# Sliding-window attention in the first block: scaling of the probabilities by the inverse denominator moved from the vector engine to GpSimd, with new semaphore counters

A Trainium2 kernel in raw Bass, reviewed for correctness before it was run.

## The reference

~~~python
import math
import jax, jax.numpy as jnp
from jax import lax
import numpy as np
D_MODEL = 1024
BATCH = 1
SEQ = 1024
DEPTH = 1
MIX_WIDTH = D_MODEL
HG_HEADS = 4
HG_DK = 128
HG_DV = 128
HG_KEY_WIDTH = HG_HEADS * HG_DK
HG_VAL_WIDTH = HG_HEADS * HG_DV
HG_CHUNK = 64
ATT_HEADS = 8
ATT_KV_HEADS = 2
ATT_GROUP = ATT_HEADS // ATT_KV_HEADS
ATT_HD = 64
ATT_Q_WIDTH = ATT_HEADS * ATT_HD
ATT_KV_WIDTH = ATT_KV_HEADS * ATT_HD
WINDOW = 128
ATT_BLOCK = 128
HG_COLS = 2 * HG_KEY_WIDTH + 2 * HG_VAL_WIDTH
ATT_COLS = ATT_Q_WIDTH + 2 * ATT_KV_WIDTH
IN_COLS = HG_COLS + ATT_COLS
D_FF = 2816
CONV_W = 3
EPS = 1e-6
def rmsnorm(x, w, eps=EPS):
    xf = x.astype(jnp.float32)
    inv = lax.rsqrt(jnp.mean(xf * xf, axis=-1, keepdims=True) + eps)
    return (xf * inv * w.astype(jnp.float32)).astype(x.dtype)
def hgrn2_chunkwise(q, k, v, log_f):
    B, S, H, DK = q.shape
    DV = v.shape[-1]
    n = S // HG_CHUNK
    def to_chunks(a):
        return a.astype(jnp.float32).reshape(B, n, HG_CHUNK, H, a.shape[-1]).transpose(1, 0, 3, 2, 4)
    qc, kc, vc, gc = to_chunks(q), to_chunks(k), to_chunks(v), to_chunks(log_f)
    causal = jnp.tril(jnp.ones((HG_CHUNK, HG_CHUNK), dtype=bool))[:, :, None]
    def step(state, inp):
        qi, ki, vi, gi = inp
        b = jnp.cumsum(gi, axis=2)
        rel = b[:, :, :, None, :] - b[:, :, None, :, :]
        decay = jnp.exp(jnp.where(causal, rel, -jnp.inf))
        scores = jnp.einsum('bhtk,bhsk,bhtsk->bhts', qi, ki, decay)
        intra = jnp.einsum('bhts,bhsv->bhtv', scores, vi)
        inter = jnp.einsum('bhtk,bhkv->bhtv', qi * jnp.exp(b), state)
        b_last = b[:, :, -1:, :]
        new_state = state * jnp.exp(b_last)[:, :, 0, :, None] + jnp.einsum(
            'bhsk,bhsv->bhkv', ki * jnp.exp(b_last - b), vi)
        return new_state, intra + inter
    state0 = jnp.zeros((B, H, DK, DV), jnp.float32)
    _, out = lax.scan(step, state0, (qc, kc, vc, gc))
    return out.transpose(1, 0, 3, 2, 4).reshape(B, S, H, DV)
def sliding_window_attention_with_sinks(q, k, v, sinks):
    B, S = q.shape[0], q.shape[1]
    nb = S // ATT_BLOCK
    scale = 1.0 / math.sqrt(ATT_HD)
    qb = q.astype(jnp.float32).reshape(B, nb, ATT_BLOCK, ATT_KV_HEADS, ATT_GROUP, ATT_HD)
    def band_keys(a):
        ap = jnp.pad(a.astype(jnp.float32), ((0, 0), (ATT_BLOCK, 0), (0, 0), (0, 0)))
        ap = ap.reshape(B, nb + 1, ATT_BLOCK, ATT_KV_HEADS, ATT_HD)
        return jnp.concatenate([ap[:, :-1], ap[:, 1:]], axis=2)
    kb, vb = band_keys(k), band_keys(v)
    scores = jnp.einsum('bnqhgd,bnkhd->bnhgqk', qb, kb) * scale
    qi = jnp.arange(ATT_BLOCK)[:, None]
    kj = jnp.arange(2 * ATT_BLOCK)[None, :]
    dist = qi + ATT_BLOCK - kj
    band = (dist >= 0) & (dist < WINDOW)
    key_pos = jnp.arange(nb)[:, None] * ATT_BLOCK + jnp.arange(2 * ATT_BLOCK)[None, :] - ATT_BLOCK
    mask = band[None] & (key_pos >= 0)[:, None, :]
    scores = jnp.where(mask[None, :, None, None], scores, -jnp.inf)
    sink = sinks.astype(jnp.float32).reshape(ATT_KV_HEADS, ATT_GROUP)[None, None, :, :, None, None]
    m = jnp.maximum(jnp.max(scores, axis=-1, keepdims=True), sink)
    p = jnp.exp(scores - m)
    denom = jnp.sum(p, axis=-1, keepdims=True) + jnp.exp(sink - m)
    out = jnp.einsum('bnhgqk,bnkhd->bnqhgd', p / denom, vb)
    return out.reshape(B, S, ATT_HEADS * ATT_HD)
def causal_depthwise_conv(a, w, b):
    C = a.shape[-1]
    y = lax.conv_general_dilated(
        a, w[:, None, :].astype(a.dtype), window_strides=(1,), padding=[(CONV_W - 1, 0)],
        dimension_numbers=('NWC', 'WIO', 'NWC'), feature_group_count=C)
    return y + b.astype(a.dtype)
def first_inputs(seed: int = 0) -> dict:
    key = jax.random.key(seed)
    ks = jax.random.split(key, 16)
    f32 = jnp.float32
    nrm = lambda k, shape, s: jax.random.normal(k, shape, f32) * s
    return {
        "x": jax.random.normal(ks[0], (BATCH, SEQ, D_MODEL), f32),
        "norm_mix_w": 1.0 + nrm(ks[1], (DEPTH, D_MODEL), 0.02),
        "w_in": nrm(ks[2], (DEPTH, D_MODEL, IN_COLS), D_MODEL ** -0.5),
        "b_attn": nrm(ks[3], (DEPTH, ATT_COLS), 0.02),
        "lb_logits": nrm(ks[4], (DEPTH + 1, HG_KEY_WIDTH), 0.1),
        "hg_norm_w": 1.0 + nrm(ks[5], (DEPTH, HG_DV), 0.02),
        "sinks": nrm(ks[6], (DEPTH, ATT_HEADS), 0.5),
        "w_out": nrm(ks[7], (DEPTH, MIX_WIDTH, D_MODEL), MIX_WIDTH ** -0.5),
        "norm_ffn_w": 1.0 + nrm(ks[8], (DEPTH, D_MODEL), 0.02),
        "w_gate": nrm(ks[9], (DEPTH, D_MODEL, D_FF), D_MODEL ** -0.5),
        "w_up": nrm(ks[10], (DEPTH, D_MODEL, D_FF), D_MODEL ** -0.5),
        "conv_w": nrm(ks[11], (DEPTH, CONV_W, D_FF), CONV_W ** -0.5),
        "conv_b": nrm(ks[12], (DEPTH, D_FF), 0.02),
        "w_down": nrm(ks[13], (DEPTH, D_FF, D_MODEL), D_FF ** -0.5),
        "final_norm_w": 1.0 + nrm(ks[14], (D_MODEL,), 0.02),
    }
def first_block(x, norm_mix_w, w_in, b_attn, lb_logits, hg_norm_w, sinks, w_out,
              norm_ffn_w, w_gate, w_up, conv_w, conv_b, w_down, final_norm_w):
    B, S, _ = x.shape
    lb_all = jnp.cumsum(jax.nn.softmax(lb_logits.astype(jnp.float32), axis=0), axis=0)[:DEPTH]
    h = x
    for l in range(DEPTH):
        u = rmsnorm(h, norm_mix_w[l])
        proj = u @ w_in[l]
        hq, hf, hi, hg, att = jnp.split(
            proj, [HG_KEY_WIDTH, 2 * HG_KEY_WIDTH, 2 * HG_KEY_WIDTH + HG_VAL_WIDTH, HG_COLS], axis=-1)
        lb = lb_all[l]
        f = lb + (1.0 - lb) * jax.nn.sigmoid(hf.astype(jnp.float32))
        log_f = jnp.log(f).reshape(B, S, HG_HEADS, HG_DK)
        k_hg = (1.0 - f).reshape(B, S, HG_HEADS, HG_DK)
        q_hg = hq.astype(jnp.float32).reshape(B, S, HG_HEADS, HG_DK) * (HG_DK ** -0.5)
        v_hg = hi.reshape(B, S, HG_HEADS, HG_DV)
        o_hg = hgrn2_chunkwise(q_hg, k_hg, v_hg, log_f)
        o_hg = rmsnorm(o_hg, hg_norm_w[l]).reshape(B, S, HG_VAL_WIDTH)
        o_hg = (o_hg * jax.nn.silu(hg.astype(jnp.float32))).astype(h.dtype)
        att = att + b_attn[l]
        aq, ak, av = jnp.split(att, [ATT_Q_WIDTH, ATT_Q_WIDTH + ATT_KV_WIDTH], axis=-1)
        o_att = sliding_window_attention_with_sinks(
            aq.reshape(B, S, ATT_HEADS, ATT_HD),
            ak.reshape(B, S, ATT_KV_HEADS, ATT_HD),
            av.reshape(B, S, ATT_KV_HEADS, ATT_HD),
            sinks[l]).astype(h.dtype)
        mix = jnp.concatenate([o_hg, o_att], axis=-1)
        h = h + mix @ w_out[l]
        v = rmsnorm(h, norm_ffn_w[l])
        gate = causal_depthwise_conv(v @ w_gate[l], conv_w[l], conv_b[l])
        h = h + (jax.nn.silu(gate) * (v @ w_up[l])) @ w_down[l]
    return rmsnorm(h, final_norm_w)
POOL_WINDOWS = (2, 4, 8, 16)
N_POOL_GROUPS = len(POOL_WINDOWS)
POOL_GROUP_DIM = D_MODEL // 8
POOL_W = N_POOL_GROUPS * POOL_GROUP_DIM
FOX_HEADS = 8
FOX_HEAD_DIM = 64
FOX_W = FOX_HEADS * FOX_HEAD_DIM
Q_BLOCK = 128
OFF_POOL = 0
OFF_Q = OFF_POOL + POOL_W
OFF_K = OFF_Q + FOX_W
OFF_V = OFF_K + FOX_W
OFF_F = OFF_V + FOX_W
OFF_GP = OFF_F + FOX_HEADS
OFF_GF = OFF_GP + D_MODEL
IN_W = OFF_GF + D_MODEL
N_MEM = 256
X_HEADS = 4
X_HEAD_DIM = 128
X_W = X_HEADS * X_HEAD_DIM
CONV_WIDTH = 3
RMS_EPS = 1e-6
def rms_norm(x, g):
    xf = x.astype(jnp.float32)
    y = xf * lax.rsqrt(jnp.mean(xf * xf, axis=-1, keepdims=True) + RMS_EPS)
    return (y * g.astype(jnp.float32)).astype(x.dtype)
def shift_right(z, n):
    return jnp.pad(z, ((0, 0), (n, 0), (0, 0)))[:, : z.shape[1]]
def pool_mixer(u, pool_w, pool_scale):
    B, S, _ = u.shape
    uf = u.astype(jnp.float32)
    cs = jnp.cumsum(uf, axis=1)
    t = jnp.arange(S)
    outs = []
    for g, w in enumerate(POOL_WINDOWS):
        sl = slice(g * POOL_GROUP_DIM, (g + 1) * POOL_GROUP_DIM)
        csg = cs[..., sl]
        cnt = jnp.minimum(t + 1, w).astype(jnp.float32)[None, :, None]
        outs.append((csg - shift_right(csg, w)) / cnt - uf[..., sl])
    pooled = jnp.stack(outs, axis=2).astype(u.dtype)
    mixed = jnp.einsum("bsgc,gcd->bsgd", pooled, pool_w).reshape(B, S, POOL_W)
    return mixed * pool_scale
def fox_attention(q, k, v, log_f):
    B, S, H, Dh = q.shape
    nb = S // Q_BLOCK
    scale = 1.0 / math.sqrt(Dh)
    cT = jnp.cumsum(log_f.astype(jnp.float32), axis=1).transpose(0, 2, 1)
    qb = q.reshape(B, nb, Q_BLOCK, H, Dh).transpose(1, 0, 2, 3, 4)
    cb = cT.reshape(B, H, nb, Q_BLOCK).transpose(2, 0, 1, 3)
    kpos = jnp.arange(S)
    def one_block(args):
        qi, ci, bi = args
        s = jnp.einsum("bqhd,bkhd->bhqk", qi, k, preferred_element_type=jnp.float32) * scale
        s = s + ci[..., :, None] - cT[:, :, None, :]
        qpos = bi * Q_BLOCK + jnp.arange(Q_BLOCK)
        s = jnp.where(kpos[None, :] <= qpos[:, None], s, -jnp.inf)
        p = jax.nn.softmax(s, axis=-1)
        return jnp.einsum("bhqk,bkhd->bqhd", p.astype(v.dtype), v)
    out = lax.map(one_block, (qb, cb, jnp.arange(nb)))
    return out.transpose(1, 0, 2, 3, 4).reshape(B, S, H * Dh)
def mem_attention(h, mem_n, w_xq, w_xkv, w_xo):
    B, S, _ = h.shape
    M = mem_n.shape[1]
    q = (h @ w_xq).reshape(B, S, X_HEADS, X_HEAD_DIM)
    kv = mem_n @ w_xkv
    k = kv[..., :X_W].reshape(B, M, X_HEADS, X_HEAD_DIM)
    v = kv[..., X_W:].reshape(B, M, X_HEADS, X_HEAD_DIM)
    s = jnp.einsum("bqhd,bmhd->bhqm", q, k, preferred_element_type=jnp.float32) / math.sqrt(X_HEAD_DIM)
    p = jax.nn.softmax(s, axis=-1)
    o = jnp.einsum("bhqm,bmhd->bqhd", p.astype(v.dtype), v).reshape(B, S, X_W)
    return o @ w_xo
def conv_ffn(h, w_up, conv_w, conv_b, w_down):
    z = h @ w_up
    zc = conv_w[2] * z + conv_w[1] * shift_right(z, 1) + conv_w[0] * shift_right(z, 2) + conv_b
    g, u = zc[..., :D_FF], zc[..., D_FF:]
    return (jax.nn.gelu(g, approximate=True) * u) @ w_down
def second_inputs(seed: int = 0) -> dict:
    key = jax.random.key(seed)
    ks = jax.random.split(key, 32)
    L, D = DEPTH, D_MODEL
    f32 = jnp.float32
    def nrm(k, shape, fan_in):
        return jax.random.normal(k, shape, f32) * (fan_in ** -0.5)
    def gain(k):
        return 1.0 + 0.05 * jax.random.normal(k, (L, D), f32)
    b_forget = (jnp.linspace(1.0, 5.0, FOX_HEADS, dtype=f32)[None, :]
                + 0.1 * jax.random.normal(ks[5], (L, FOX_HEADS), f32))
    return {
        "x": jax.random.normal(ks[0], (BATCH, SEQ, D), f32),
        "mem": jax.random.normal(ks[1], (BATCH, N_MEM, D), f32),
        "mix_pre_g": gain(ks[2]),
        "mix_post_g": gain(ks[3]),
        "w_in": nrm(ks[4], (L, D, IN_W), D),
        "b_forget": b_forget,
        "pool_w": nrm(ks[6], (L, N_POOL_GROUPS, POOL_GROUP_DIM, POOL_GROUP_DIM), POOL_GROUP_DIM),
        "pool_scale": 1.0 + 0.1 * jax.random.normal(ks[7], (L, POOL_W), f32),
        "w_pool_br": nrm(ks[8], (L, POOL_W, D), POOL_W),
        "w_fox_br": nrm(ks[9], (L, FOX_W, D), FOX_W),
        "w_mix_out": nrm(ks[10], (L, D, D), D),
        "xa_pre_g": gain(ks[11]),
        "xa_post_g": gain(ks[12]),
        "mem_g": gain(ks[13]),
        "w_xq": nrm(ks[14], (L, D, X_W), D),
        "w_xkv": nrm(ks[15], (L, D, 2 * X_W), D),
        "w_xo": nrm(ks[16], (L, X_W, D), X_W),
        "ffn_pre_g": gain(ks[17]),
        "ffn_post_g": gain(ks[18]),
        "w_up": nrm(ks[19], (L, D, 2 * D_FF), D),
        "conv_w": nrm(ks[20], (L, CONV_WIDTH, 2 * D_FF), CONV_WIDTH),
        "conv_b": 0.01 * jax.random.normal(ks[21], (L, 2 * D_FF), f32),
        "w_down": nrm(ks[22], (L, D_FF, D), D_FF),
    }
def second_block(x, mem, mix_pre_g, mix_post_g, w_in, b_forget, pool_w, pool_scale,
              w_pool_br, w_fox_br, w_mix_out, xa_pre_g, xa_post_g, mem_g, w_xq, w_xkv,
              w_xo, ffn_pre_g, ffn_post_g, w_up, conv_w, conv_b, w_down):
    B, S, _ = x.shape
    for l in range(DEPTH):
        h = rms_norm(x, mix_pre_g[l])
        z = h @ w_in[l]
        u_pool = z[..., OFF_POOL:OFF_Q]
        q = z[..., OFF_Q:OFF_K].reshape(B, S, FOX_HEADS, FOX_HEAD_DIM)
        k = z[..., OFF_K:OFF_V].reshape(B, S, FOX_HEADS, FOX_HEAD_DIM)
        v = z[..., OFF_V:OFF_F].reshape(B, S, FOX_HEADS, FOX_HEAD_DIM)
        log_f = jax.nn.log_sigmoid((z[..., OFF_F:OFF_GP] + b_forget[l]).astype(jnp.float32))
        gate_pool = jax.nn.sigmoid(z[..., OFF_GP:OFF_GF])
        gate_fox = jax.nn.sigmoid(z[..., OFF_GF:])
        y_pool = pool_mixer(u_pool, pool_w[l], pool_scale[l]) @ w_pool_br[l]
        y_fox = fox_attention(q, k, v, log_f) @ w_fox_br[l]
        merged = gate_pool * y_pool + gate_fox * y_fox
        x = x + rms_norm(merged @ w_mix_out[l], mix_post_g[l])
        h = rms_norm(x, xa_pre_g[l])
        mem_n = rms_norm(mem, mem_g[l])
        x = x + rms_norm(mem_attention(h, mem_n, w_xq[l], w_xkv[l], w_xo[l]), xa_post_g[l])
        h = rms_norm(x, ffn_pre_g[l])
        x = x + rms_norm(conv_ffn(h, w_up[l], conv_w[l], conv_b[l], w_down[l]), ffn_post_g[l])
    return x
def setup_inputs(seed=0):
    out = dict(first_inputs(seed))
    for name, value in second_inputs(seed + 1).items():
        if name != "x":
            out[name + "_2"] = value
    return out
def reference(
    x, norm_mix_w, w_in, b_attn, lb_logits, hg_norm_w, sinks, w_out, norm_ffn_w, w_gate, w_up,
    conv_w, conv_b, w_down, final_norm_w, mem_2, mix_pre_g_2, mix_post_g_2, w_in_2, b_forget_2,
    pool_w_2, pool_scale_2, w_pool_br_2, w_fox_br_2, w_mix_out_2, xa_pre_g_2, xa_post_g_2,
    mem_g_2, w_xq_2, w_xkv_2, w_xo_2, ffn_pre_g_2, ffn_post_g_2, w_up_2, conv_w_2, conv_b_2,
    w_down_2,
):
    x = first_block(
        x, norm_mix_w, w_in, b_attn, lb_logits, hg_norm_w, sinks, w_out, norm_ffn_w, w_gate,
        w_up, conv_w, conv_b, w_down, final_norm_w,
    )
    return second_block(
        x, mem_2, mix_pre_g_2, mix_post_g_2, w_in_2, b_forget_2, pool_w_2, pool_scale_2,
        w_pool_br_2, w_fox_br_2, w_mix_out_2, xa_pre_g_2, xa_post_g_2, mem_g_2, w_xq_2, w_xkv_2,
        w_xo_2, ffn_pre_g_2, ffn_post_g_2, w_up_2, conv_w_2, conv_b_2, w_down_2,
    )
_drawn_inputs = setup_inputs
def setup_inputs(seed=0):
    import zlib
    import numpy as np
    out = dict(_drawn_inputs(seed))
    spreads = {}
    factors = {'b_attn': 3.208,
     'hg_norm_w': 4.715,
     'sinks': 8.0,
     'norm_ffn_w': 3.562,
     'conv_b': 4.933,
     'conv_b_2': 8.0}
    for name, (base, spread) in spreads.items():
        noise = np.random.default_rng([zlib.crc32(name.encode()), seed]).standard_normal(out[name].shape)
        drawn = base * np.exp(spread * noise) if base else spread * noise
        out[name] = __import__('jax').numpy.asarray(drawn.astype(out[name].dtype))
    for name, factor in factors.items():
        out[name] = (out[name] * factor).astype(out[name].dtype)
    return out
~~~

## The kernel before

This version passed the check below.

Parts that the change does not touch are left out, as marked.

~~~python
from contextlib import ExitStack
import concourse.bass as bass
from concourse import mybir
F32 = mybir.dt.float32
F32R = mybir.dt.float32r
BF16 = mybir.dt.bfloat16
I32 = mybir.dt.int32
U8 = mybir.dt.uint8
ALU = mybir.AluOpType
ACT = mybir.ActivationFunctionType
AX = mybir.AxisListType
P = 128
T = 1024
D = 1024
KT = D // P
HALF = 512
CH = 256
DFF = 2816
FG = DFF // CH
NBLK = T // P
MEM = 256
EPS = 1e-6
NEG = -1e30
HG = 4
LEVELS = 7
HG_SCALE = 128 ** -0.5
PARAM_ROWS = [
# ... lines 28 to 34 left out
PCOL = {}
# ... lines 36 to 40 left out
N_CONSTS = 28
N_PARAM_DMAS = sum(len(r) for r in PARAM_ROWS)
def weight_segments(a):
# ... lines 44 to 48 left out
    w_xq, w_xkv, w_xo = (tiles(a[n]) for n in ("w_xq_2", "w_xkv_2", "w_xo_2"))
    def cols(w, base, step, n=CH):
        return lambda i: w[:, :, bass.ds(i * step + base, n)]
    return {
# ... lines 53 to 86 left out
def program(nc, a, out):
# ... lines 88 to 101 left out
    with ExitStack() as ctx:
        def sb(name, shape, dt=F32):
            return ctx.enter_context(nc.sbuf_tensor(name, shape, dt))
        def sem(name):
            return ctx.enter_context(nc.semaphore(name))
        def dram(name, shape):
            return nc.dram_tensor(name, shape, F32, kind="Internal").ap()
# ... lines 109 to 121 left out
        SC = sb("SC", [P, 6144])
# ... lines 123 to 142 left out
        PS = ctx.enter_context(nc.psum_tensor("PS", [P, 8, HALF], F32))
# ... lines 144 to 173 left out
        released = {}
        def release(seg, pos, counter, first, each):
            released[seg, pos] = (counter, first, each)
        passed = {e.engine: sem(f"passed_{n}") for n, e in (("act", nc.scalar), ("dve", nc.vector), ("pool", nc.gpsimd), ("sp", nc.sync))}
# ... lines 178 to 190 left out
        class Stage:
# ... lines 192 to 198 left out
            def setup(self): pass
            def ready(self, k): return None
            def tensor(self, pe): pass
            def scalar(self, act): pass
# ... lines 203 to 209 left out
        def apart(e):
            e.sem_inc(passed[e.engine], 1)
        def half_tiles(pe, H, L, fs, k, n_k, h, banks, full=None):
            for f in fs:
                for j, (w, u) in enumerate(((H, UH), (H, UL), (L, UH))):
# ... lines 215 to 221 left out
        XN = XTf.rearrange("p (b n) -> p b n", b=NBLK)
        MN = sc(4 * T, 2 * T).rearrange("p (b n) -> p b n", b=2)
        PR = ULf[:, 7, half(1)]
        MJ = XN[:, 0, :]
        UM = tuple(t[:].rearrange("p a (b n) -> p (a b) n", n=MEM) for t in (aH, aL))
        mem_loaded = counter("attend_loaded1", 16)
        class Enter(Stage):
# ... lines 229 to 354 left out
            def vector(self, dve):
# ... lines 356 to 377 left out
                def scale(h):
                    dve.wait_ge(*self.rs(h + 1))
                    for b in (4 * h, 4 * h + 1):
                        dve.tensor_scalar(XN[:, b, :], XN[:, b, :], natural[:, 20 + b:21 + b], None, ALU.mult).then_inc(self.by_dve.sem, 1)
                def low(h):
                    for k in range(KT):
# ... lines 384 to 407 left out
                for b in range(2):
                    dve.tensor_scalar(MN[:, b, :], MN[:, b, :], natural[:, 28 + b:29 + b], None, ALU.mult).then_inc(self.by_dve.sem, 1)
                dve.wait_ge(*self.e(1))
                bound(dve.tensor_tensor(sm[:, 20:24], sm[:, 12:16], sm[:, 16:20], ALU.add), 4)
# ... lines 412 to 414 left out
        class HalfNorm:
            def __init__(self, phases, banks, y=None, residual=None, store=False, on_tensor=(), kept=False):
                self.kept = kept
                self.on_tensor, self.totals = on_tensor, [counter(name, (KT - 1) * (len(on_tensor) > 0)) for name in ("pooling_full", "pooling_hi")]
# ... lines 419 to 593 left out
        class Join(Stage):
            follows = True
            def __init__(self, name, first, segs, norm):
                self.first, self.segs, self.norm = first, segs, norm
                super().__init__(name)
# ... lines 599 to 604 left out
            def tile(self, pe, n):
# ... lines 606 to 611 left out
                if n == 0:
                    pe.wait_ge(*first.lo(1))
                    pe.wait_ge(*first.o_lo(HG - 1))
                if t == 0:
                    pe.wait_ge(*first.wo_lo(16 if h else 12))
                pe.wait_ge(*(self.free(n - 3) if n >= 4 else first.pt_done(16) if n >= 2 else first.mx(16)))
                H, L = weights(slot, KT)
                for k in range(KT):
# ... lines 620 to 622 left out
            def tensor(self, pe):
                for n in range(3, 2 * KT):
                    self.tile(pe, n)
            def scalar(self, act):
                norm = self.norm
                act.wait_ge(*self.first.wo_full(16))
                act.wait_ge(*self.first.lo(1))
                for h in range(2):
                    act.dma_start(XT[:, :, half(h)], xres.rearrange("(k p) t -> p k t", p=P)[:, :, half(h)]).then_inc(self.res[h].sem, 16)
# ... lines 632 to 657 left out
        class FFN(Stage):
            GROUPS = FG - 1
            CHUNKS = 2 * FG
            SLOTS = (2, 1, 0)
            RING = 6
            BANK = (2, 3, 0, 1, 6, 7, 4, 5)
            BASE = (4096, 0)
            SHARED = {"tap": "hgrn_fk", "c1": "hgrn_lnf", "c2": "hgrn_scan", "gate": "hgrn_ex", "prod": "hgrn_mr", "utap": "hgrn_dd", "u1": "hgrn_pl",
# ... lines 666 to 669 left out
            UNITS = (1, 5, 6, 3, 7, 2, 4)
            SUMS = (5, 6, 3, 7)
            FIRST_TWO = ((0, 1), (0, 2), (1, 1), (0, 5), (0, 6), (1, 5), (0, 7), (0, 3), (0, 4), (1, 6), (1, 3), (1, 7), (1, 2), (1, 4))
            BLOCK = {1: 2, 6: 2, 7: 2, 4: 2, 5: 1, 3: 1, 2: 0}
# ... lines 674 to 780 left out
            def head(self, pe):
                for h in range(2):
                    for slot, full in ((0, self.g_full), (1, self.u_full)):
# ... lines 784 to 787 left out
                        H, L = weights(slot, KT)
# ... lines 789 to 793 left out
            def product_of(self, pe, c, p):
# ... lines 795 to 810 left out
                H, L = self.operand(WH, c, j), self.operand(WL, c, j)
# ... lines 812 to 816 left out
            def part(self, pe, n, m):
                slot = self.SLOTS[n % 3]
                H, L = weights(slot, 2)
# ... lines 820 to 1009 left out
            def vector(self, dve):
# ... lines 1011 to 1061 left out
                def multiply(g, f):
# ... lines 1063 to 1067 left out
                    dve.tensor_tensor(self.g[f], self.up[f] if self.second else self.tokens_of(1, f), self.g[f], ALU.mult).then_inc(self.prod.sem, 1)
                def ups(g, c=None):
                    if self.second:
                        for f in self.halves(g):
# ... lines 1072 to 1189 left out
            def sync(self, sp):
# ... lines 1191 to 1269 left out
                sp.wait_ge(*self.rows_ready(self.CHUNKS))
            def gpsimd(self, pool):
                def units(c):
                    order = self.unit_order(c)
# ... lines 1274 to 1319 left out
        class First(Stage):
            follows = True
            CHUNKS = (("v", 0, "in1_v_mk", 0), ("mk", 0, "in1_v_mk", 1), ("mk", 1, "mem", 0), ("mv", 0, "mem", 1), ("mv", 1, "mem_g", 0),
                      ("g", 0, "mem_g", 1), ("f", 1, "in1_fq2", 0), ("q", 1, "in1_fq2", 1), ("v", 1, "in1_vg2", 0), ("g", 1, "in1_vg2", 1),
                      ("a", 0, "in1_a", 0), ("a", 1, "in1_a", 1), ("kv", 0, "in1_kv", 0))
            AHEAD = 8
            STEPS = 9
            HEADS_AT = (9, 11, 13)
# ... lines 1328 to 1333 left out
            def setup(self):
# ... lines 1335 to 1357 left out
                self.o_stored, self.o_loaded = s("o_stored"), s("o_loaded")
                def x(j):
                    return XTf[:, j * T:(j + 1) * T]
                self.q, self.v, self.b, self.k, self.KE, self.KET, self.o = (x(j) for j in range(7))
                self.E = [x(7), sc(T, T)]
                self.M = [sc(5 * T, T), sc(2 * T, T)]
                self.ST, self.Q0, self.S = sc(0, T), sc(3 * T, T), sc(4 * T, T)
                self.F = self.E[1]
                self.R = self.S
                self.ends = sm[:, 0:NBLK]
                self.g, self.f = aHf[:, 0, :], aHf[:, 1, :]
                self.level = [PS[:, 4, :], PS[:, 5, :]]
                self.w_loaded = [c("attend_loaded0", 64), c("attend_loaded1", 64)]
                self.wV_loaded, self.o_hi, self.o_lo = s("wV_loaded"), s("o_hi"), s("o_lo")
                self.s_full, self.m_ready, self.e_done = c("attend_s_full", 16), c("attend_m_ready", 16), c("attend_exp_done", 16)
                self.mx, self.inv, self.p_ready = c("attend_mx", 16), c("attend_inv", 32), c("attend_den", 32)
                self.pt_full, self.pt_done = c("attend_pt_full", 16), c("attend_pt_copied", 16)
                self.wo_full, self.wo_hi, self.wo_lo = c("attend_o_full", 16), c("turnheads_hi", 16), c("turnheads_free", 16)
                self.es = c("join_res1", 16)
                self.wQ = [self.b, self.k, self.q, self.v]
                self.wK = [self.KE, self.KET]
                self.wV = self.E[0]
                self.wP = [self.E[1], self.M[1], self.ST]
                self.wPT = [[sc((3 + j) * T + i * HALF, HALF) for i in range(2)] for j in range(2)]
            def first_tiles(self, pe):
                for h in range(2):
                    for pos in range(2):
                        if h == 0:
                            pe.wait_ge(w_ready[pos], use("in1_fq", pos, 0) + 2)
                        H, L = weights(pos, KT)
                        for k in range(KT):
                            if pos == 0:
                                pe.wait_ge(*self.enter.lo[h](max(k + 1, 4) if h else k + 1))
                            half_tiles(pe, H, L, (0, 1), k, KT, h, (4 * pos + h, 4 * pos + 2 + h), self.h_full if h else None)
                            if h == 0:
                                self.enter.between(pe, pos, k)
            def products(self, pe):
                n = 0
                for what, _, seg, pos in self.CHUNKS:
                    slot = segments[seg][1][pos][0]
                    pe.wait_ge(w_ready[slot], use(seg, pos, 0) + 2)
                    H, L = weights(slot, KT)
                    for part in range(self.parts(what)):
                        pe.wait_ge(*(self.q_done(n - 1) if n >= 2 else self.h_done(1)))
                        bank = PS[:, n % 2, :]
                        tokens, width, c0, u = (), CH, 0, (UH, UL)
                        if what == "v":
                            tokens = (2 * part, 2 * part + 1)
# ... lines 1406 to 1452 left out
            def head_step(self, pe, h, p):
# ... lines 1454 to 1492 left out
                if p == 8:
# ... lines 1494 to 1500 left out
                    mm.then_inc(self.oo.sem, 1)
            def window_keys(self, b):
                return (0, 1) if b == 0 else (b - 1, 2)
            def window(self, pe):
                def scores(u):
                    g, b = u // 8, u % 8
                    k0, nk = self.window_keys(b)
                    if b == 0:
                        pe.wait_ge(*self.w_loaded[g](64))
                    pe.wait_ge(*(self.mx(u - 1) if u >= 2 else self.q_done(self.n)))
                    for i in range(4):
                        r, t = i // 2, i % 2
                        rows = slice(r * 64, (r + 1) * 64)
                        mm = pe.matmul(pair(2 * (u % 2))[:, i * CH:i * CH + nk * P], self.wQ[2 * g + t][rows, b * P:(b + 1) * P],
                                       self.wK[g][rows, k0 * P:(k0 + nk) * P], start=True, stop=True)
                    mm.then_inc(self.s_full.sem, 1)
                def turn(u):
                    k0, nk = self.window_keys(u % 8)
                    pe.wait_ge(*self.p_ready(2 * u + 2))
                    pe.wait_ge(*(self.pt_done(u) if u >= 1 else self.l2(HG)))
                    for j in range(nk):
                        for i in range(4):
                            tr = pe.transpose(PS[:, 2 + j, i * P:(i + 1) * P], self.wP[u % 3][:, i * CH + j * P:i * CH + (j + 1) * P], ident[:])
                    tr.then_inc(self.pt_full.sem, 1)
                def values(u):
                    g, b = u // 8, u % 8
                    k0, nk = self.window_keys(b)
                    pe.wait_ge(*self.pt_done(u + 1))
                    if u == 0:
                        pe.wait_ge(*self.wV_loaded(16))
                    pe.wait_ge(*(self.wo_lo(u - 1) if u >= 2 else self.n1(HG)))
                    for r in range(2):
                        for j in range(nk):
                            mm = pe.matmul(PS[r * 64:(r + 1) * 64, 6 + u % 2, 0:CH], self.wV[:, (k0 + j) * P + g * 64:(k0 + j) * P + (g + 1) * 64],
                                           self.wPT[u % 2][j][:, r * CH:(r + 1) * CH], start=j == 0, stop=j == nk - 1)
                    mm.then_inc(self.wo_full.sem, 1)
                for t in range(16 + 3):
# ... lines 1538 to 1545 left out
                    if t >= 16:
                        self.then.tile(pe, t - 16)
# ... lines 1548 to 1561 left out
            def scalar(self, act):
# ... lines 1563 to 1575 left out
                def evacuations():
                    n, tile = 0, 0
                    for what, i, seg, pos in self.CHUNKS:
                        for part in range(self.parts(what)):
# ... lines 1580 to 1582 left out
                            else:
                                j, z = 2 + tile % 2, aLf[:, tile % 2, :]
                            first = part % 2 == 0
                            if first and uses[j]:
                                act.wait_ge(*self.zst[j](uses[j]))
                            act.wait_ge(*self.q_full(n + 1))
# ... lines 1589 to 1603 left out
                            n += 1
                            if what in ("mk", "mv") or not first:
                                act.wait_ge(*self.q_done(n))
                                rows = slice(f * P, (f + 1) * P)
# ... lines 1608 to 1610 left out
                                elif what == "v":
                                    store(j, vt[:, 2 * part - 2:2 * part + 2, i * CH:(i + 1) * CH], z.rearrange("p (t n) -> p t n", t=4), f"v{i}{part // 2}")
                                elif what == "mk":
                                    store(j, mk[i * CH:(i + 1) * CH, :].rearrange("(f p) n -> p f n", p=P), o.rearrange("p (f n) -> p f n", f=2), "mk")
                                elif what == "mv":
                                    store(j, mv[:, i * CH:(i + 1) * CH].rearrange("(t p) n -> p t n", p=P), o.rearrange("p (t n) -> p t n", t=2), "mv")
                                elif part == 1:
                                    store(j, ak1[:, :], z, "k")
# ... lines 1619 to 1725 left out
                        load(self.wK[g][r * 64:(r + 1) * 64, :], ak1[g * 64:(g + 1) * 64, :], self.w_loaded[g], "k")
                for h in range(HG):
                    for p in range(self.STEPS):
                        head_step(h, p)
                        if p == 8 and h + 1 < HG:
                            logarithm(h + 1)
                        if p:
                            next(evacuated)
                last = HG - 1
                squares(last)
                load_queries(3)
                load(self.wV.rearrange("p (c n) -> p c n", c=NBLK), v1.rearrange("(c p) n -> p c n", p=P)[:, :, 512:640], self.wV_loaded, "kv")
                def probs(u):
                    nk = self.window_keys(u % 8)[1]
                    act.wait_ge(*self.m_ready(u + 1))
                    nm, den = self.columns(1, u), self.columns(3, u)
                    act.activation(self.columns(2, u), self.columns(2, u), ACT.Exp).then_inc(self.es.sem, 1)
                    for i in range(4):
                        x = self.wP[u % 3][:, i * CH:i * CH + nk * P]
                        e = act.activation(x, x, ACT.Exp, bias=nm[:, i:i + 1], scale=0.125, accum_out=den[:, i:i + 1])
                    e.then_inc(self.e_done.sem, 1)
                def turned(u):
                    n = self.window_keys(u % 8)[1] * HALF
                    act.wait_ge(*self.pt_full(u + 1))
                    if u == 1:
                        act.wait_ge(*self.n1(HG))
                    if u >= 2:
                        act.wait_ge(*self.wo_full(u - 1))
                    act.activation(sc((3 + u % 2) * T, n), pair(1)[:, 0:n], ACT.Copy).then_inc(self.pt_done.sem, 1)
                def high(u):
                    g, b = u // 8, u % 8
                    act.wait_ge(*self.wo_full(u + 1))
                    act.activation(UH[:, 4 + 2 * g:6 + 2 * g, b * P:(b + 1) * P], PS[:, 6 + u % 2, 0:CH].rearrange("p (t n) -> p t n", t=2),
                                   ACT.Copy).then_inc(self.wo_hi.sem, 1)
                for t in range(16 + 4):
# ... lines 1761 to 1766 left out
                    if t in self.HEADS_AT:
                        h = self.HEADS_AT.index(t)
                        act.wait_ge(*self.o_loaded(16))
                        act.activation(UH[:, h, :], ULf[:, h, :], ACT.Copy).then_inc(self.o_hi.sem, 1)
                    if t == 1:
                        root(last)
                    if t == 4:
                        act.wait_ge(*self.n2(HG))
                        act.activation(UH[:, last, :], self.o, ACT.Copy).then_inc(self.hi.sem, 1)
                    if t == 0:
                        log_of_sums(last)
                        act.wait_ge(*self.o_stored(16 * last))
                        act.dma_start(ULf[:, 0:last, :], o1.rearrange("(k p) t -> p k t", p=P)).then_inc(self.o_loaded.sem, 16)
            def columns(self, what, u):
                return sm[:, what * 8 + (u % 2) * 4:what * 8 + (u % 2) * 4 + 4]
            def vector(self, dve):
                for k in range(KT):
                    dve.wait_ge(*self.m_hi(k + 1))
                    dve.scalar_tensor_tensor(out=UM[1][:, k, :], in0=self.memory_tile(k), scalar=pc("mem_g_2", k), in1=UM[0][:, k, :].bitcast(F32),
                                             op0=ALU.mult, op1=ALU.subtract).then_inc(self.m_lo.sem, 1)
                def halves(t, m):
                    v = t.rearrange("p (n h m) -> p n h m", h=2, m=m)
                    return v[:, :, 0, :], v[:, :, 1, :]
                def normed(h):
                    dve.wait_ge(*self.r2(h + 1))
                    dve.scalar_tensor_tensor(out=self.o, in0=pair(3), scalar=pc("hg_norm_w"), in1=self.R,
                                             op0=ALU.mult, op1=ALU.mult).then_inc(self.n1.sem, 1)
                def gated(h):
                    dve.wait_ge(*self.n1(h + 1))
                    dve.wait_ge(*self.g_loaded(h * 16 + 16))
                    dve.tensor_tensor(self.o, self.o, self.g, ALU.mult).then_inc(self.n2.sem, 1)
                def head_step(h, p):
# ... lines 1799 to 1827 left out
                    if p == 0:
# ... lines 1829 to 1831 left out
                        F = self.F if h else self.E[0]
# ... lines 1833 to 1886 left out
                def maximum(u):
                    g = u // 8
                    nk = self.window_keys(u % 8)[1]
                    mx, nm, es = self.columns(0, u), self.columns(1, u), self.columns(2, u)
                    dve.wait_ge(*self.s_full(u + 1))
                    if u >= 3:
                        dve.wait_ge(*self.pt_full(u - 2))
                    for i in range(4):
                        m = dve.tensor_tensor_reduce(out=self.wP[u % 3][:, i * CH:i * CH + nk * P], in0=pair(2 * (u % 2))[:, i * CH:i * CH + nk * P],
                                                     in1=band[:, (2 - nk) * P:2 * P], scale=1.0, scalar=-3.0e38, op0=ALU.add, op1=ALU.max,
                                                     accum_out=mx[:, i:i + 1])
                    m.then_inc(self.mx.sem, 1)
                    dve.wait_ge(*self.mx(u + 1))
                    def by_parity(t):
                        return t[:, 4 * g:4 * g + 4].rearrange("p (t r) -> p r t", r=2)
                    def pairs(t):
                        return t.rearrange("p (r t) -> p r t", r=2)
                    dve.scalar_tensor_tensor(out=pairs(nm), in0=pairs(mx), scalar=-0.125, in1=by_parity(nsink), op0=ALU.mult, op1=ALU.min)\
                       .then_inc(self.inv.sem, 1)
                    dve.wait_ge(*self.inv(2 * u + 1 if u == 0 else 2 * u))
                    dve.tensor_tensor(pairs(es), pairs(nm), by_parity(psink), ALU.add).then_inc(self.m_ready.sem, 1)
                def divide(u):
                    nk = self.window_keys(u % 8)[1]
                    es, den = self.columns(2, u), self.columns(3, u)
                    dve.wait_ge(*self.e_done(u + 1))
                    dve.tensor_tensor(den, den, es, ALU.add).then_inc(self.p_ready.sem, 1)
                    dve.wait_ge(*self.p_ready(2 * u + 1))
                    dve.reciprocal(den, den).then_inc(self.inv.sem, 1)
                    dve.wait_ge(*self.inv(2 * u + 3 if u < 15 else 32))
                    for i in range(4):
                        x = self.wP[u % 3][:, i * CH:i * CH + nk * P]
                        d = dve.tensor_scalar(x, x, den[:, i:i + 1], None, ALU.mult)
                    d.then_inc(self.p_ready.sem, 1)
                def low(u):
                    g, b = u // 8, u % 8
                    dve.wait_ge(*self.wo_hi(u + 1))
                    t = UL[:, 4 + 2 * g:6 + 2 * g, b * P:(b + 1) * P]
                    dve.tensor_tensor(t, PS[:, 6 + u % 2, 0:CH].rearrange("p (t n) -> p t n", t=2),
                                      UH[:, 4 + 2 * g:6 + 2 * g, b * P:(b + 1) * P].bitcast(F32), ALU.subtract).then_inc(self.wo_lo.sem, 1)
                last = HG - 1
                for t in range(16 + 4):
                    if t < 16:
                        maximum(t)
                    if 0 <= t - 1 < 16:
                        divide(t - 1)
                    if t == 2:
                        normed(last)
                    if t == 3:
# ... lines 1935 to 1944 left out
        class Second(Stage):
            follows = True
            ORDER = 4 * (7, 1, 6, 2, 5, 3, 4, 0)
            GATES = (("in2_g0", 0), ("in2_g0", 1), ("in2_g1", 0), ("in2_g1", 1), ("in2_g2", 0), ("in2_g2", 1), ("in2_g3", 0), ("in2_g3", 1))
            AHEAD = 3
            UNITS = 32
            N_GATES = 32
# ... lines 1952 to 1954 left out
            def setup(self):
# ... lines 1956 to 1972 left out
                n = self.UNITS
                self.s_full, self.mx, self.m_ready, self.e_done = c("attend_s_full", n), c("attend_mx", n), c("attend_m_ready", n), c("attend_exp_done", n)
                self.inv, self.p_ready = c("attend_inv", n), c("attend_den", n)
                self.pieces = [(self.blocks(u) + 3) // 4 for u in range(n)]
                self.before = [sum(self.pieces[:u]) for u in range(n + 1)]
# ... lines 1978 to 2006 left out
            def piece(self, u, i):
                n = min(4, self.blocks(u) - 4 * i) * P
                return n, sc(self.PT0 + 4 * i * P, n)
            def columns(self, what, u):
                at = what * 8 + (u % 4) * 2
                return sm[:, at:at + 2]
            def head(self, pe):
                norm = self.norm
                for h in range(2):
                    for pos in range(2):
# ... lines 2017 to 2019 left out
                        H, L = weights(slot, KT)
                        for k in range(KT):
                            if pos == 0:
                                pe.wait_ge(*norm.lo[h](k + 1))
                            half_tiles(pe, H, L, (0, 1), k, KT, h, (4 * pos + h, 4 * pos + 2 + h), self.p_full if h else None)
                            norm.between(pe, h, pos, k)
            def quantum(self, pe, n):
# ... lines 2027 to 2038 left out
                if n < 2:
                    H, L = (t[slot][:, 0:T].rearrange("p (k n) -> p k n", k=KT) for t in (wh, wl))
# ... lines 2041 to 2043 left out
                H, L = weights(slot, KT)
# ... lines 2045 to 2065 left out
            def gate(self, pe, q, ks):
# ... lines 2067 to 2074 left out
                H, L = weights(slot, KT)
                for k in ks:
                    half_tiles(pe, H, L, (f,), k, KT, h, {f: bank}, self.g_full)
            def scores(self, pe, u):
# ... lines 2079 to 2082 left out
                if u:
                    pe.wait_ge(*self.mx(u))
                else:
                    pe.wait_ge(*self.q_done(24))
# ... lines 2087 to 2095 left out
            def turn(self, pe, u, pieces):
                for i in pieces:
                    if i >= self.pieces[u]:
                        continue
                    if i == 0:
                        pe.wait_ge(*self.p_ready(u + 1))
                    before = (self.odd if i % 2 else self.even)[u] + i // 2
                    if before:
# ... lines 2104 to 2109 left out
            def values(self, pe, u):
# ... lines 2111 to 2115 left out
                for k in range(b + 1):
                    for r in range(2):
                        V = self.V[k // 4][:, k % 4, (2 * j + r) * 64:(2 * j + r + 1) * 64]
                        mm = pe.matmul(PS[r * 64:(r + 1) * 64, 7, 0:P], V, sc(self.PT0 + (r * (b + 1) + k) * P, P), start=k == 0, stop=k == b)
                mm.then_inc(self.o_full.sem, 1)
            def tensor(self, pe):
# ... lines 2122 to 2133 left out
                for t in range(self.UNITS + 2):
# ... lines 2135 to 2144 left out
                    if t == self.UNITS:
                        self.then.tile(pe, 0)
                    if 1 <= t <= self.UNITS:
                        self.turn(pe, t - 1, (0, 1))
            def scalar(self, act):
# ... lines 2150 to 2230 left out
                for t in range(self.UNITS + 2):
# ... lines 2232 to 2252 left out
                    if t % 8 == 1 and t // 8 < 3:
                        if t > 1:
                            act.wait_ge(*self.mx(t - 1))
                        self.load(act, t // 8 + 1)
                    if t == 25:
                        act.wait_ge(*self.mx(24))
                        act.dma_start(XTf[:, 0:4 * T].rearrange("p (g n) -> p g n", g=4), zpool.rearrange("(g p) n -> p g n", p=P))\
                           .then_inc(self.turned_loaded[0].sem, 16)
# ... lines 2261 to 2264 left out
                for j, t in enumerate((aHf, aLf)):
                    act.dma_start(t[:], o2[j * CH:(j + 1) * CH, :].rearrange("(k p) t -> p k t", p=P)).then_inc(self.turned_loaded[1 + j].sem, 16)
            def high(self, act, gs):
                for g in gs:
# ... lines 2269 to 2275 left out
            def vector(self, dve):
                x, t, one = (sc(j * T, T)[0:8, :] for j in (4, 5, 3))
                for h in range(2):
                    dve.wait_ge(*self.q_full(h + 1))
                    dve.tensor_scalar(x[:, half(h)], PS[0:8, h, :], binv[0:8, :], None, ALU.add).then_inc(self.x_done.sem, 1)
                dve.memset(one, 1.0).then_inc(self.f_dve.sem, 1)
                dve.wait_ge(*self.f_act(3))
# ... lines 2283 to 2286 left out
                dve.wait_ge(*self.f_dve(3))
                dve.tensor_scalar(x, x, -8.0, None, ALU.mult).then_inc(self.f_dve.sem, 1)
                n = [0]
                def done(ins):
# ... lines 2291 to 2317 left out
                def maximum(u):
# ... lines 2319 to 2322 left out
                    for r in range(2):
                        p = self.probs(u, r)
                        n = self.blocks(u) * P // 2
                        m = dve.tensor_tensor_reduce(out=p, in0=pair(r)[:, 0:n], in1=self.bias[j % 2][r][:, 0:n], scale=1.0, scalar=-3.0e38,
                                                     op0=ALU.add, op1=ALU.max, accum_out=mx[:, r:r + 1])
                    m.then_inc(self.mx.sem, 1)
                    dve.wait_ge(*self.mx(u + 1))
                    dve.tensor_scalar(self.columns(1, u), mx, -0.125, None, ALU.mult).then_inc(self.m_ready.sem, 1)
                def divide(u):
                    den = self.columns(2, u)
                    dve.wait_ge(*self.e_done(u + 1))
                    dve.reciprocal(den, den).then_inc(self.inv.sem, 1)
                    dve.wait_ge(*self.inv(u + 1))
                    for r in range(2):
                        p = self.probs(u, r)
                        d = dve.tensor_scalar(p, p, den[:, r:r + 1], None, ALU.mult)
                    d.then_inc(self.p_ready.sem, 1)
                for t in range(self.UNITS + 2):
                    if t >= 2:
# ... lines 2342 to 2349 left out
        class Branches(Stage):
# ... lines 2351 to 2361 left out
            def tile(self, pe, n):
# ... lines 2363 to 2366 left out
                if n == 0:
                    pe.wait_ge(*self.second.mx(32))
                if n == 2:
                    pe.wait_ge(*self.second.pt_act(self.second.even[32]))
# ... lines 2371 to 2375 left out
                H, L = weights(slot, 4)
# ... lines 2377 to 2384 left out
            def tensor(self, pe):
                for n in range(1, 16):
                    self.tile(pe, n)
# ... lines 2388 to 2439 left out
        class Chain(Stage):
            UNITS = 16
# ... lines 2442 to 2472 left out
            def product(k, h):
                return (UHf, ULf)[k // 4][:, 4 + k % 4, half(1)] if h else Chain.residual(k, 0)
            def columns(self, what, t):
                return sm[:, what * 8 + (t % 4) * 2:what * 8 + (t % 4) * 2 + 2]
            def scores_bank(self, t):
# ... lines 2478 to 2480 left out
            def mix_tiles(self, pe):
                norm = self.mixed
                def part(n, ks):
# ... lines 2484 to 2489 left out
                    H, L = weights(pos, KT)
# ... lines 2491 to 2501 left out
            def query_tile(self, pe, h, j, ks=range(KT)):
# ... lines 2503 to 2507 left out
                H, L = weights(pos, KT)
# ... lines 2509 to 2528 left out
            def turn(self, pe, u):
                g, r = u // 2, u % 2
                pe.wait_ge(*self.p_ready(u + 1))
                if g >= 1 and r == 0:
                    pe.wait_ge(*self.pt0(g))
# ... lines 2534 to 2549 left out
            def out_tile(self, pe, n, ks=range(4)):
# ... lines 2551 to 2566 left out
                H, L = weights(pos, 4)
# ... lines 2568 to 2726 left out
            def vector(self, dve):
# ... lines 2728 to 2751 left out
                def divide(t):
                    dve.wait_ge(*self.e_done(t + 1))
                    inv = self.columns(2, t)
                    dve.reciprocal(inv, self.columns(1, t)).then_inc(self.inv.sem, 1)
                    dve.wait_ge(*self.inv(t + 1))
                    for b in range(2):
                        x = self.Pb[t % 3][:, b * MEM:(b + 1) * MEM]
                        d = dve.tensor_scalar(x, x, inv[:, b:b + 1], None, ALU.mult)
                    d.then_inc(self.p_ready.sem, 1)
                def turned(g):
                    dve.wait_ge(*self.pt_full(2 * g + 2))
# ... lines 2763 to 2833 left out
        class Closing:
            BLOCKS = (4, 5, 6, 7, 0, 1, 2, 3)
# ... lines 2836 to 2901 left out
        enter = Enter("enter")
        first = First("first", enter)
        norm_ffn1 = HalfNorm([("split", "norm_ffn_w")], ((4,), (5,)), kept=True)
        join = first.then = Join("out1", first, ("out1_a", "out1_b"), norm_ffn1)
        final = HalfNorm([("scale", "final_norm_w"), ("split", "mix_pre_g_2")], ((4, 5), (5, 7)), store=True)
        ffn1 = FFN("ffn1", "ffn1", False, norm_ffn1, (join.free(2 * KT),), final)
# ... lines 2908 to 2920 left out
        def _(sp):
# ... lines 2922 to 2947 left out
            turn_out.store(sp)
        @block.gpsimd
        def _(pool):
            n = 0
# ... lines 2952 to 2976 left out
            for seg, (iters, chunks) in segments.items():
                def body(i, first=False):
                    for pos, (slot, src) in enumerate(chunks):
                        ap = src(i)
                        m = ap.shape[1] * ap.shape[2]
                        u = use(seg, pos, i)
                        pool.wait_ge(raw_loaded[slot], u * 16 + 16)
                        if not first:
                            counter, at, each = released[seg, pos]
                            pool.wait_ge(*counter((i - 1) * each + at))
                        elif slot in held:
                            pool.wait_ge(*held[slot])
                        apart(pool)
                        n = m // 4
                        for j in range(5):
                            if j < 4:
                                cols = slice(j * n, (j + 1) * n)
                                pool.tensor_copy(wh[slot][:, cols], raw[slot % 2][:, cols]).then_inc(hi_done[slot], 1)
                            if j:
                                cols = slice((j - 1) * n, j * n)
                                pool.wait_ge(hi_done[slot], u * 4 + j)
                                low = pool.tensor_tensor(wl[slot][:, cols], raw[slot % 2][:, cols], wh[slot][:, cols].bitcast(F32), ALU.subtract)
                        low.then_inc(w_ready[slot], 1)
                body(0, first=True)
                if iters > 1:
                    with nc.Fori(1, iters, engines=(pool.engine,), hint_back_edge=True) as i:
                        body(i)
                for pos, (slot, _) in enumerate(chunks):
                    counter, at, each = released[seg, pos]
                    held[slot] = counter((iters - 1) * each + at)
                if seg in ffn_after:
                    ffn_after[seg].gpsimd(pool)
                    held.update(ffn_after[seg].held())
        def run(e, method, own):
            for stage in stages:
                stage.after(e)
                part = {"tensor": stage.tensor, "scalar": stage.scalar, "vector": stage.vector}[method]
                part(e)
                e.drain().then_inc(own, 1)
        @block.tensor
# ... lines 3017 to 3024 left out
def kernel(**inputs):
# ... lines 3026 to 3030 left out
    for name, value in inputs.items():
        v = np.ascontiguousarray(value)
        arrays["in_" + name] = v
        aps[name] = nc.dram_tensor("in_" + name, v.shape, mybir.dt.from_np(v.dtype), kind="ExternalInput").ap()
    out = nc.dram_tensor("out", (1, T, D), F32, kind="ExternalOutput").ap()
# ... lines 3036 to 3039 left out
~~~

## The change

The window-attention loop keeps the vector engine busy with maxima, denominators, the scaling of the probabilities and the low halves of the output. The change gives the four per-unit scalings to the Pool queue, which otherwise only splits weights there. The vector engine still forms the denominator and its reciprocal. Pool waits for that reciprocal, scales the unit's probabilities in place and counts `divided`, which releases the transposes and the reuse of the denominator columns.

~~~diff
--- before.py
+++ after.py
@@ -1369,9 +1369,10 @@
                 self.level = [PS[:, 4, :], PS[:, 5, :]]
                 self.w_loaded = [c("attend_loaded0", 64), c("attend_loaded1", 64)]
                 self.wV_loaded, self.o_hi, self.o_lo = s("wV_loaded"), s("o_hi"), s("o_lo")
                 self.s_full, self.m_ready, self.e_done = c("attend_s_full", 16), c("attend_m_ready", 16), c("attend_exp_done", 16)
-                self.mx, self.inv, self.p_ready = c("attend_mx", 16), c("attend_inv", 32), c("attend_den", 32)
+                self.mx, self.inv, self.den_ready = c("attend_mx", 16), c("attend_inv", 32), c("attend_den", 16)
+                self.divided = c("first_divided", 16)
                 self.pt_full, self.pt_done = c("attend_pt_full", 16), c("attend_pt_copied", 16)
                 self.wo_full, self.wo_hi, self.wo_lo = c("attend_o_full", 16), c("turnheads_hi", 16), c("turnheads_free", 16)
                 self.es = c("join_res1", 16)
                 self.wQ = [self.b, self.k, self.q, self.v]
@@ -1515,9 +1516,9 @@
                                        self.wK[g][rows, k0 * P:(k0 + nk) * P], start=True, stop=True)
                     mm.then_inc(self.s_full.sem, 1)
                 def turn(u):
                     k0, nk = self.window_keys(u % 8)
-                    pe.wait_ge(*self.p_ready(2 * u + 2))
+                    pe.wait_ge(*self.divided(u + 1))
                     pe.wait_ge(*(self.pt_done(u) if u >= 1 else self.l2(HG)))
                     for j in range(nk):
                         for i in range(4):
                             tr = pe.transpose(PS[:, 2 + j, i * P:(i + 1) * P], self.wP[u % 3][:, i * CH + j * P:i * CH + (j + 1) * P], ident[:])
@@ -1737,8 +1738,10 @@
                 load(self.wV.rearrange("p (c n) -> p c n", c=NBLK), v1.rearrange("(c p) n -> p c n", p=P)[:, :, 512:640], self.wV_loaded, "kv")
                 def probs(u):
                     nk = self.window_keys(u % 8)[1]
                     act.wait_ge(*self.m_ready(u + 1))
+                    if u >= 2:
+                        act.wait_ge(*self.divided(u - 1))
                     nm, den = self.columns(1, u), self.columns(3, u)
                     act.activation(self.columns(2, u), self.columns(2, u), ACT.Exp).then_inc(self.es.sem, 1)
                     for i in range(4):
                         x = self.wP[u % 3][:, i * CH:i * CH + nk * P]
@@ -1778,8 +1781,16 @@
                         act.wait_ge(*self.o_stored(16 * last))
                         act.dma_start(ULf[:, 0:last, :], o1.rearrange("(k p) t -> p k t", p=P)).then_inc(self.o_loaded.sem, 16)
             def columns(self, what, u):
                 return sm[:, what * 8 + (u % 2) * 4:what * 8 + (u % 2) * 4 + 4]
+            def gpsimd(self, pool):
+                for u in range(16):
+                    nk, den = self.window_keys(u % 8)[1], self.columns(3, u)
+                    pool.wait_ge(*self.inv(2 * u + 3 if u < 15 else 32))
+                    for i in range(4):
+                        x = self.wP[u % 3][:, i * CH:i * CH + nk * P]
+                        d = pool.tensor_scalar(x, x, den[:, i:i + 1], None, ALU.mult)
+                    d.then_inc(self.divided.sem, 1)
             def vector(self, dve):
                 for k in range(KT):
                     dve.wait_ge(*self.m_hi(k + 1))
                     dve.scalar_tensor_tensor(out=UM[1][:, k, :], in0=self.memory_tile(k), scalar=pc("mem_g_2", k), in1=UM[0][:, k, :].bitcast(F32),
@@ -1905,19 +1916,13 @@
                        .then_inc(self.inv.sem, 1)
                     dve.wait_ge(*self.inv(2 * u + 1 if u == 0 else 2 * u))
                     dve.tensor_tensor(pairs(es), pairs(nm), by_parity(psink), ALU.add).then_inc(self.m_ready.sem, 1)
                 def divide(u):
-                    nk = self.window_keys(u % 8)[1]
                     es, den = self.columns(2, u), self.columns(3, u)
                     dve.wait_ge(*self.e_done(u + 1))
-                    dve.tensor_tensor(den, den, es, ALU.add).then_inc(self.p_ready.sem, 1)
-                    dve.wait_ge(*self.p_ready(2 * u + 1))
+                    dve.tensor_tensor(den, den, es, ALU.add).then_inc(self.den_ready.sem, 1)
+                    dve.wait_ge(*self.den_ready(u + 1))
                     dve.reciprocal(den, den).then_inc(self.inv.sem, 1)
-                    dve.wait_ge(*self.inv(2 * u + 3 if u < 15 else 32))
-                    for i in range(4):
-                        x = self.wP[u % 3][:, i * CH:i * CH + nk * P]
-                        d = dve.tensor_scalar(x, x, den[:, i:i + 1], None, ALU.mult)
-                    d.then_inc(self.p_ready.sem, 1)
                 def low(u):
                     g, b = u // 8, u % 8
                     dve.wait_ge(*self.wo_hi(u + 1))
                     t = UL[:, 4 + 2 * g:6 + 2 * g, b * P:(b + 1) * P]
@@ -2997,8 +3002,10 @@
                                 pool.wait_ge(hi_done[slot], u * 4 + j)
                                 low = pool.tensor_tensor(wl[slot][:, cols], raw[slot % 2][:, cols], wh[slot][:, cols].bitcast(F32), ALU.subtract)
                         low.then_inc(w_ready[slot], 1)
                 body(0, first=True)
+                if seg == "out1_a":
+                    first.gpsimd(pool)
                 if iters > 1:
                     with nc.Fori(1, iters, engines=(pool.engine,), hint_back_edge=True) as i:
                         body(i)
                 for pos, (slot, _) in enumerate(chunks):
~~~

## The check

The check is the build for the chip, then a run in the instruction-level simulator with its race detector on. The run must end, and the outputs must be finite and agree with the reference within bounds. The ways it can end:

A. it passes
B. a data race: two accesses to the same memory (SBUF, PSUM or DRAM) that nothing orders, a PSUM bank conflict among them
C. a semaphore race: a wait that different increments can meet, or an increment or clear that is not ordered with a wait and can change what the wait sees
D. deadlock or hang: instructions wait on each other for ever, whether the build finds the cycle, the simulator stops, or the run times out
E. NaN or inf turns up in an output or on the way
F. wrong values: finite, but they differ from the reference by more than the check allows
G. a read of memory that was never written or still holds another tile's data, or an access out of bounds
H. the build refuses the kernel: no space, an operand or instruction that the hardware rules do not allow, or a check of the builder such as low-precision accumulation
I. the chip stops the program with an error

## The review, before the run

**Place of the new Pool work (riskiest).** Pool runs in order, and `first.gpsimd(pool)` holds it for all 16 units after `body(0, first=True)` of `out1_a`.
- What comes before it: the earlier input weights and the first `out1_a` chunks. Their slots are released by the products, and window scores 0 and 1 already wait for `self.q_done(self.n)`. Nothing visible makes Pool's arrival depend on the window.
- What is delayed: later `out1_a` trips, `out1_b` and the FFN. Inside the window PE runs only `self.then.tile(pe, t - 16)` for tiles 0 to 2. At 128 rows a tile and 256 a chunk, these need chunks 0 and 1, which two chunks in `body(0)` would cover.
- Even if tile 2 needed a later chunk, Pool's loop waits only on `inv`. `inv` needs scores up to 15 and turns up to 13, not turn 15.
- `first` is a parameter only inside `body`. The call outside it sees the stage object.

**`inv` numbering.** DVE runs `maximum(t)` then `divide(t-1)`. The increments run max0=1, max1=2, div0=3, max2=4, div1=5, and so on to max15=30, div14=31, div15=32. Pool's `2 * u + 3 if u < 15 else 32` names exactly the reciprocal of unit u. Only DVE increments it, in order, so dropping DVE's own wait leaves no ambiguity. `maximum(u+2)` still waits for `inv(2u+4)`.

**`attend_den`.** One increment per unit remains, 16 in all, which matches the new count of 16. The wait is `den_ready(u + 1)`. The base for later stages moves with the declared count.

**`divided`.** There are 16 increments, all by Pool on the last of four scalings. The weight splitter already relies on the last of several Pool instructions for `w_ready`. PE waits for `u + 1`, ACT for `u - 1`.

**Denominator columns.** They alternate by `u % 2`.
- ACT accumulates unit u, DVE adds and inverts, Pool reads.
- ACT next writes them for u+2, and the new wait there is `divided(u + 1)`, exactly Pool's unit u. By the waits in `maximum` and `probs` alone: Without it this would be a race, because `m_ready` no longer covers the scaling.
- DVE's reciprocal is ordered before ACT's write through `inv` and `divided`.

**`nm` and `es`.** `maximum(u+2)` overwrites them after `divide(u)` waited for `e_done(u+1)`. The add that reads `es` is followed by `den_ready(u+1)`. Safe.

**`wP`, three buffers.**
- ACT's exponentials reach Pool through `e_done`, DVE and `inv`. Pool reaches PE through `divided(u+1)`.
- DVE rewrites the buffer in unit u+3 after `pt_full(u+1)`, whose transpose followed Pool.
- Pool touches the same `nk*P` columns as the transposes read, so no stale column appears.

**After the window.** Later users of SC or `sm` come after `high(15)` or `low(15)`, which wait on `wo_full(16)` and `wo_hi(16)`. Both follow turn 15 and therefore `divided(16)`.

**Cycle check.** ACT `probs(u)` needs Pool's u-2, which needs `divide(u-2)` on DVE. DVE issues that before `maximum(u)`, whose `m_ready` ACT already waited for. Turn u needs `divide(u)`, as before. No new cycle.

**PSUM.** Pool touches only SBUF: `wP` lies in SC and `den` in `sm`. The Trainium skill's PSUM page, which bars GpSimd from PSUM, is respected. Score, transpose and value banks keep their guards.

**Pool cores.** The GPSIMD reference page warns about reading partitions another core wrote in the preceding Pool instruction. Here each instruction works in place on the same partitions and on disjoint columns.

**Numerics and operands.** The same fp32 multiply with a `[P, 1]` fp32 scalar, and no new uninitialised read. Sharing the SBUF port with DVE costs time only.

**Least trust.** The placement inside `out1_a`, because the slot table and PE loop are not fully shown. Next is the extra semaphore `first_divided`: heavy sharing of names suggests a limited supply. A leftover use of First's old `p_ready` in unshown lines would also stop the build.

Chances: A 82%, B 4%, C 2%, D 5%, E 0.5%, F 1%, G 0.5%, H 4.5%, I 0.5%.

Forecast: A.

## The result

The version passed the check. It also gave the right result on a Trainium2 chip.

## Why

The pass and the correct chip run show that the kernel gives the right result in these runs. The reasons below come from the code; no run with a line left out is shown, so each "slip" is not run.

**Reciprocal to Pool.** `inv` counts two kinds of DVE step.
- In trip t DVE does `maximum(t)`, then `divide(t - 1)`. The counts run max0 = 1, max1 = 2, div0 = 3, max2 = 4, div1 = 5, up to max15 = 30, div14 = 31, div15 = 32.
- Pool's `pool.wait_ge(*self.inv(2 * u + 3 if u < 15 else 32))` names exactly the reciprocal of unit u.
- Only DVE increments it, so no other increment can meet the wait.
- Waiting for `2 * u + 2` instead would let Pool read `den` after a maximum and before the reciprocal. Without the special case, unit 15 would wait for 33, while this stage raises the count only to 32.

**Denominator columns.** `columns(3, u)` alternates by `u % 2`, so ACT's `accum_out` for unit u writes the columns Pool read for unit u - 2.
- Before the change, the scalings ran on DVE ahead of `maximum(u)`, so `m_ready(u + 1)` covered them. After it, by the printed waits, `m_ready(u + 1)` reaches Pool at best through `pt_full(u - 2)` in `maximum(u)`, which covers units up to u - 3.
- The added `act.wait_ge(*self.divided(u - 1))` counts units 0 to u - 2, which is the exact bound. Without it, the printed waits leave Pool's unit u - 2 uncovered; whether the unprinted order of calls in the loops of PE and ACT would cover it is not shown. A wait with `u - 2` would ask for one unit too few.

**Probabilities.** `wP[u % 3]` passes from ACT through `e_done` to DVE, through `inv` to Pool, and through `divided(u + 1)` to PE's transposes.
- DVE writes that buffer again in unit u + 3, after `dve.wait_ge(*self.pt_full(u - 2))`, read with u + 3 in place of u. That is the transpose of unit u, which followed Pool.
- The increment of `divided` sits on the last of four Pool instructions. By the Trainium skill's GPSIMD Engine Reference, an instruction completes only when all eight cores are done, and each core takes instructions in order. The four work in place on disjoint columns, and no core needs another core's partitions.

**Counts.** The old code raised `attend_den` twice per unit; the new code raises it once. The declaration falls from 32 to 16, and the wait becomes `den_ready(u + 1)`. `Second` uses the same name for its own `p_ready`. If declared counts set the next stage's base, which the unprinted body of `counter` decides, a leftover 32 would make `Second` wait for 16 increments that never come.

**Place on Pool.** The call follows `body(0, first=True)` of `out1_a` and precedes the `Fori`.
- Pool's loop waits only for `inv`. The last value needs `maximum(15)`, which needs `pt_full(13)`, so turns 0 to 12, and `probs(15)`, which needs `divided(14)`. By the printed waits these need Pool units 0 to 13, which come earlier in the same loop.
- The small slip is to call it after the `Fori`, where `ffn_after` is handled. If `out1_a` has more than one trip, the order would be as follows. On PE, `turn(0)` comes before any `self.then.tile(pe, t - 16)`. On Pool, trip 1 of the `Fori` would come before unit 0 of the scaling. PE would wait in `turn(0)` for `divided(1)`. Pool would wait for a release that, if a join tile gives it, lies behind `turn(0)`. Neither could move.

**Unsettled.** The trip count of `out1_a`, the slots its chunks use and the body of `counter` are not printed, so the margin around the placement rests on inference. No timing is shown, so whether DVE gained anything is open.

## On a chip

A simulator pass leaves open how the eight Pool cores run against each other and how Pool and DVE contend for their shared SBUF ports; the Trainium skill's GPSIMD Engine Reference says that consecutive Pool instructions do not synchronise the cores. In the code, the four scalings stay within each core's own partitions and every hand-over goes through a semaphore, so neither should change values. The run on a Trainium2 chip gave the right result, which supports this but measures no margin.

## The review in hindsight

The forecast was right. The deciding step was the treatment of the denominator columns: "Without it this would be a race, because `m_ready` no longer covers the scaling." It names the ordering that in-order execution on DVE used to give for nothing, and checks that `divided(u + 1)` for unit u + 2 restores it exactly. That a race would follow without the wait is stronger than the print, because the order of calls in the loops of PE and ACT is left out and `turn` also waits for `divided`.

The listing of the `inv` values closed the other dangerous place, because a shared counter with an irregular start and end is easy to misnumber. The cycle check and the walk from `inv` back to turn 13 closed the placement as far as the printed code allows.

The fears of a short semaphore supply and of a leftover `p_ready` ended with the build. Another statement was stronger than its support: "Later users of SC or `sm` come after `high(15)` or `low(15)`" names no line that orders those users, though the pass is consistent with it.

## What to carry to other kernels

When work moves from one engine to another, list every ordering that the old engine's program order gave for free, such as the reuse of small statistics columns, and find the wait that now replaces each. Write out the values of any counter that two kinds of step raise, including its first and last units, and match the declared total to the new number of increments. Check where the new loop sits in the receiving engine's own queue: work ahead of it must not need what only its results can release.
